# A change to a kernel

A Trainium2 kernel in Tile for eight cores. Each change is traced through the code before it is run; then its result is given, and at the end why.

## The inputs

From the reference program:

~~~python
D_MODEL = 2048
BATCH = 1
SEQ = 256
DEPTH = 1
GRID_W = 64
CTX_LEN = 256
N_MIXERS = 3
CHUNK = 64
EPS = 1e-6
GATE_CLIP = 30.0
FFN_HIDDEN = -(-8 * D_MODEL // (3 * 256)) * 256
HG_DK = 128
HG_HEADS = D_MODEL // HG_DK
HG_KEY_W = HG_HEADS * HG_DK
HG_DV = D_MODEL // HG_HEADS
HG_VAL_W = HG_HEADS * HG_DV
GLA_HEADS = 4
GLA_KEY_W = D_MODEL // 2
GLA_VAL_W = D_MODEL
GLA_DK = GLA_KEY_W // GLA_HEADS
GLA_DV = GLA_VAL_W // GLA_HEADS
GLA_GATE_RANK = 16
GLA_GATE_NORM = 16.0
DN_DK = 128
DN_DV = 128
DN_QK_HEADS = D_MODEL // 128
DN_V_HEADS = 2 * DN_QK_HEADS
DN_KEY_W = DN_QK_HEADS * DN_DK
DN_VAL_W = DN_V_HEADS * DN_DV
DN_QKV_W = 2 * DN_KEY_W + DN_VAL_W
CONV_K = 5
N_HG = (DEPTH + N_MIXERS - 1) // N_MIXERS
N_GLA = (DEPTH + N_MIXERS - 2) // N_MIXERS
N_DN = DEPTH // N_MIXERS
kernel_name = "hybrid_bidir_hgrn2_gla_deltanet_dit"
~~~

The reference program's inputs, by name, type and shape, before any split over the cores:

~~~text
x: bfloat16 [1, 256, 2048]
c: bfloat16 [1, 2048]
ctx: bfloat16 [1, 256, 2048]
c_ctx: bfloat16 [2048]
w_ada: bfloat16 [1, 2048, 12288]
b_ada: bfloat16 [1, 12288]
norm_mix: bfloat16 [1, 2048]
norm_ffn: bfloat16 [1, 2048]
hg_lb_logits: bfloat16 [1, 2048]
hg_w_in: bfloat16 [1, 2048, 6144]
hg_w_f: bfloat16 [1, 2, 2048, 2048]
hg_o_norm: bfloat16 [1, 128]
hg_w_o: bfloat16 [1, 2048, 2048]
gla_w_in: bfloat16 [0, 2048, 6144]
gla_w_g1: bfloat16 [0, 2, 2048, 16]
gla_w_g2: bfloat16 [0, 2, 16, 1024]
gla_b_g: bfloat16 [0, 2, 1024]
gla_o_norm: bfloat16 [0, 512]
gla_w_o: bfloat16 [0, 2048, 2048]
dn_w_in: bfloat16 [0, 2048, 12288]
dn_conv: bfloat16 [0, 5, 8192]
dn_w_b: bfloat16 [0, 2, 2048, 32]
dn_w_a: bfloat16 [0, 2, 2048, 32]
dn_a_log: bfloat16 [0, 2, 32]
dn_dt_bias: bfloat16 [0, 2, 32]
dn_o_norm: bfloat16 [0, 128]
dn_w_o: bfloat16 [0, 4096, 2048]
ffn_w_gate: bfloat16 [1, 2048, 5632]
ffn_w_up: bfloat16 [1, 2048, 5632]
ffn_w_down: bfloat16 [1, 5632, 2048]
final_norm: bfloat16 [2048]
~~~

## The kernel

This version passes the check below.

~~~python
import numpy as np
import concourse.bass as bass
from concourse import mybir
from concourse.bass import ds
from contextlib import ExitStack
F32 = mybir.dt.float32
BF16 = mybir.dt.bfloat16
U8 = mybir.dt.uint8
ACT = mybir.ActivationFunctionType
ALU = mybir.AluOpType
ALL = ("core_a", "core_b", "hbm")
EPS = 1e-6
D = 2048
KT = 16
GROUPS = [list(range(8))]
PIECES = (256, 256, 192)
ROWB = 16
ROWF = 28
ROWO = 30
def input_shard_spec():
    return {
        "hg_w_f": (None, None, None, ALL),
        "hg_w_o": (None, None, ALL),
        "ffn_w_gate": (None, None, ALL),
        "ffn_w_up": (None, None, ALL),
        "ffn_w_down": (None, ALL, None),
    }
def _masks():
    i = np.arange(128)
    s, t = i[:, None], i[None, :]
    m = np.zeros((128, 7, 128), np.uint8)
    for l in range(7):
        m[:, l, :] = ((s >> (l + 1)) == (t >> (l + 1))) & ((s >> l) != (t >> l))
    return m
def kernel(tc, ins, outs):
    nc = tc.nc
    out = outs[0]
    pid = nc.partition_id()
    V, S, G, T, P = nc.vector, nc.scalar, nc.gpsimd, nc.tensor, nc.sync
    E = mybir.EngineType
    def col(g):
        return ds(pid * 256 + g * 2048, 256)
    masks_d = nc.inline_tensor(_masks(), name="lvl_masks")
    ident_d = nc.inline_tensor(np.eye(128, dtype=np.float32), name="ident32")
    def after(dma, op):
        tc.add_manual_dep(dma.ins, op.ins.name, mybir.DependencyInfo(mybir.DependencyClass.Sync, mybir.DependencyReason.DATA), reason="hold the load behind the exchange")
    with ExitStack() as es:
        pool = es.enter_context(tc.sbuf_pool(name="sb", bufs=1))
        ps = es.enter_context(tc.psum_pool(name="ps", bufs=1))
        def at(shape, dt, name, o):
            return pool.tile(shape, dt, name=name, tag=name, offset=o)
        def nbytes(shape, dt):
            n = mybir.dt.size(dt)
            for d in shape[1:]:
                n *= d
            return (n + 31) // 32 * 32
        class Region:
            def __init__(self, start, end):
                self.o, self.end = start, end
            def __call__(self, shape, dt, name):
                o = self.o
                self.o += nbytes(shape, dt)
                assert self.o <= self.end, (name, self.o, self.end)
                return at(shape, dt, name, o)
        def psb(shape, dt, name, tag):
            return ps.tile(shape, dt, name=name, tag=tag, bufs={"big": 4, "tp": 2, "sm": 2}[tag])
        K = 1024
        r1 = 0
        r2 = 41152
        r2end = r2 + 41 * K
        r3 = r2end
        r4 = r3 + 16 * K
        r5 = r4 + 32 * K
        r6 = r5 + 44 * K
        new = Region(r6 + 8 * K, 191 * K)
        R1 = Region(r1, r2)
        wf = [R1([128, 2, 4, 256], BF16, f"wf{i}") for i in range(4)]
        wq = R1([128, KT, 256], BF16, "wq")
        wvg = R1([128, KT, 512], BF16, "wvg")
        R2 = Region(r2, r2end)
        ada01 = [[R2([128, 8, 256], BF16, f"ada01_{g}{i}") for i in range(2)] for g in range(2)]
        r2b = R2.o
        xr = [R2([128, D], BF16, f"xr{j}") for j in range(4)]
        R3 = Region(r3, r4)
        aTc = [R3([128, 4, 256], BF16, f"aTc{i}") for i in range(4)]
        aTl = [R3([128, 4, 256], BF16, f"aTl{i}") for i in range(4)]
        R4 = Region(r4, r5)
        ada = [R4([128, KT, 256], BF16, f"ada{g}") for g in range(4)]
        junk = [at([128, D], BF16, f"junk{i}", r5 + i * 4 * K) for i in range(2)]
        wo = at([128, KT, 256], BF16, "wo", r6)
        vr1 = new([32, 128], BF16, "vr1")
        vr = new([31, 128], BF16, "vr")
        vc1 = new([128, 32], F32, "vc1")
        vc = new([128, 31], F32, "vc")
        sg2 = new([128, 32], F32, "sg2")
        s2 = new([128, KT, 2], BF16, "s2")
        ident32 = new([128, 128], F32, "ident32s")
        ident = new([128, 128], BF16, "ident")
        ones32 = new([128, 128], F32, "ones32")
        inv16 = new([128, 1], BF16, "inv16")
        lvl = new([128, 7, 128], U8, "lvl")
        scr = new([128, 1], F32, "scr")
        sjunk = new([128, 16], F32, "sjunk")
        scr2 = new([128, 1], F32, "scr2")
        mhalf = new([128, 2], F32, "mhalf")
        rows = new([128, 8], F32, "rows")
        modall = new([128, 8, 8], F32, "modall")
        modA = new([128, KT, 2], F32, "modA")
        modB = new([128, KT, 2], F32, "modB")
        ss = [new([128, 2], F32, f"ss{j}") for j in range(2)]
        ssb = [new([128, 2], F32, f"ssb{j}") for j in range(2)]
        xown = new([128, 2, 256], BF16, "xown")
        xT = new([128, 2, 256], BF16, "xT")
        fnb = new([128, 256], F32, "fnb")
        fnr = new([128, 256], BF16, "fnr")
        bcol = new([128, 8], F32, "bcol")
        A4 = new([128, 2], F32, "A4")
        dg5 = new([128, 2, 128], BF16, "dg5")
        hb = [new([128, 2, 128], BF16, f"hb{t}") for t in range(2)]
        man = es.enter_context(tc.manual_schedule(engines={E.PE, E.Activation, E.DVE, E.Pool, E.SP}))
        vc_ctx = ins["ctx"][0].rearrange("(j p) d -> j p d", p=128)
        xl = ins["x"][0].rearrange("(j p) d -> j p d", p=128)
        S.dma_start(out=vr1[0:16, :], in_=ins["c"][0, :].rearrange("(k p) -> k p", p=128))
        S.dma_start(out=vr1[16:32, :], in_=ins["c_ctx"][:].rearrange("(k p) -> k p", p=128))
        S.dma_start(out=ident32[:], in_=ident_d[:, :])
        V.memset(scr[:], 1.0)
        S.activation(scr[:], scr[:], ACT.Sigmoid)
        for j in range(2):
            P.dma_start(out=xr[j][:], in_=vc_ctx[j])
        P.dma_start(out=vr[0:16, :], in_=ins["norm_mix"][0, :].rearrange("(k p) -> k p", p=128))
        P.dma_start(out=vr[ROWO:ROWO + 1, :], in_=ins["hg_o_norm"][0:1, :])
        wa = ins["w_ada"][0].rearrange("(k p) c -> p k c", p=128)
        for g in range(2):
            for i in range(2):
                P.dma_start(out=ada01[g][i][:], in_=wa[:, 8 * i:8 * i + 8, col(g)])
        def load_wf(i):
            return [P.dma_start(out=wf[i][:, d], in_=ins["hg_w_f"][0, d, 512 * i:512 * i + 512, :].rearrange("(k p) c -> p k c", p=128)) for d in range(2)]
        G.memset(scr2[:], 1.0)
        G.memset(mhalf[:], -0.5)
        G.tensor_tensor(scr2[:], scr2[:], mhalf[:, 0:1], ALU.pow)
        for t in range(2):
            G.dma_start(out=vr[ROWB + 6 * t:ROWB + 6 * t + 6, :], in_=ins["b_ada"][0].rearrange("(g r) -> g r", g=6)[:, ds(pid * 256 + t * 128, 128)])
        G.dma_start(out=vr[ROWF:ROWF + 2, :], in_=ins["norm_ffn"][0, col(0)].rearrange("(t p) -> t p", p=128))
        V.memset(ones32[:], 1.0)
        V.memset(inv16[:], 1.0 / D)
        def rsqrt(t):
            G.tensor_tensor(t, t, mhalf[0:t.shape[0], 0:t.shape[1]], ALU.pow)
        def sum8(dst, src, root=True):
            n, w = dst.shape[0], 8 * (src.shape[2] if len(src.shape) == 3 else 1)
            o_, j_ = ones32[0:n, 0:w], sjunk[0:n, 0:w]
            if len(src.shape) == 3:
                o_, j_ = (a.rearrange("p (r c) -> p r c", r=8) for a in (o_, j_))
            V.tensor_tensor_reduce(j_, src, o_, 1.0, EPS, ALU.mult, ALU.add, dst)
            if root:
                rsqrt(dst)
        def columns(dst, src, n):
            p_ = psb([128, n], BF16, "pcol", "tp")
            T.transpose(p_[:], src[:], ident[0:n, 0:n])
            V.tensor_copy(dst[:], p_[:])
        def norm(i):
            def scale(j):
                for hf in range(2):
                    x_ = xr[2 * i + j][:, hf * 1024:hf * 1024 + 1024]
                    op = V.tensor_scalar(x_, x_, ss[i][:, j:j + 1], None, ALU.mult)
                return op
            for j in range(2):
                xa, xb = xr[2 * i + j][:, 0:1024], xr[2 * i + j][:, 1024:2048]
                sj, bj = ss[i][:, j:j + 1], ssb[i][:, j:j + 1]
                V.tensor_tensor_reduce(junk[1][:, 0:1024], xa, xa, 1.0 / D, EPS, ALU.mult, ALU.add, sj)
                S.activation(junk[0][:, 0:1024], xb, ACT.Square, scale=D ** -0.5, accum_out=bj)
                if i == 0 and j == 0:
                    V.tensor_copy(ident[:], ident32[:])
                if i == 0 and j == 1:
                    columns(vc1, vr1, 32)
                    S.activation(sg2[:], vc1[:], ACT.Sigmoid)
                V.tensor_tensor(sj, sj, bj, ALU.add)
                rsqrt(sj)
                if j == 1:
                    scale(0)
                    if i == 0:
                        V.tensor_tensor(s2[:].rearrange("p k w -> p w k"), vc1[:].rearrange("p (w k) -> p w k", w=2), sg2[:].rearrange("p (w k) -> p w k", w=2), ALU.mult)
            return scale(1)
        def transposes(i, j0, pt):
            for kk in range(4):
                k = 4 * i + kk
                for j in range(2):
                    T.transpose(pt[:, kk, j * 128:(j + 1) * 128], xr[j0 + j][:, k * 128:(k + 1) * 128], ident[:])
        def ctx_tile(i):
            pt = psb([128, 4, 256], BF16, "pt", "tp" if i < 2 else "big")
            transposes(i, 0, pt)
            if i % 2 == 0:
                V.tensor_copy(aTc[i][:], pt[:])
            else:
                S.copy(aTc[i][:], pt[:])
        warm = at([128, 512], BF16, "warm", r5 + 16 * K)
        V.memset(warm[:], 0.0)
        def warm_up(n):
            pw = psb([128, 512], F32, "pw", "big")
            for i in range(n):
                T.matmul(pw[:], lhsT=warm[:, 0:128], rhs=warm[:], start=True, stop=True)
        warm_up(12)
        last = norm(0)
        after(load_wf(0)[0], last)
        prc = [psb([128, 2, 2], F32, f"prc{ct}", "sm") for ct in range(2)]
        def prow(g, halves=(0, 1)):
            for i in halves:
                for ct in range(2):
                    for k in range(8 * i, 8 * i + 8):
                        T.matmul(prc[ct][:, g, :], lhsT=ada01[g][i][:, k % 8, ct * 128:(ct + 1) * 128], rhs=s2[:, k, :], start=(k == 0), stop=(k == KT - 1))
        bias = vc[:, ROWB:ROWB + 12].rearrange("p (t g) -> p g t", g=6)
        warm_up(7)
        prow(0, (0,))
        prow(0, (1,))
        warm_up(1)
        ctx_tile(0)
        columns(vc, vr, 31)
        warm_up(1)
        prow(1, (0,))
        ctx_tile(1)
        warm_up(1)
        prow(1, (1,))
        rv = rows[:].rearrange("p (g t w) -> p g t w", g=2, t=2)
        for ct in range(2):
            last = V.tensor_tensor(rv[:, :, ct], prc[ct][:], bias[:, 0:2, ct].unsqueeze(2).to_broadcast([128, 2, 2]), ALU.add)
        ctx_tile(2)
        ctx_tile(3)
        warm_up(2)
        with tc.collective(replica_groups=GROUPS, shared_outs=[modall[:]], sems=1) as cc:
            (recv,) = cc.sems
            n = cc.remote_dma_broadcast_einops(modall[:], rows[:], remote_sem=recv, repeat="R p f -> S p R f")
            cc.wait_inc(recv, n, acquire=[modall[:]])
        after(load_wf(1)[1], last)
        load_wf(2)
        for j in range(2):
            P.dma_start(out=xr[2 + j][:], in_=xl[j])
        load_wf(3)
        wi = ins["hg_w_in"][0].rearrange("(k p) c -> p k c", p=128)
        P.dma_start(out=wq[:], in_=wi[:, :, col(0)])
        P.dma_start(out=wvg[:, :, 0:256], in_=wi[:, :, col(1)])
        P.dma_start(out=wvg[:, :, 256:512], in_=wi[:, :, col(2)])
        P.dma_start(out=xown[:], in_=ins["x"][0].rearrange("(j p) d -> p j d", p=128)[:, :, col(0)])
        P.dma_start(out=lvl[:], in_=masks_d[:, :, :])
        P.dma_start(out=fnr[:], in_=ins["final_norm"][col(0)].unsqueeze(0).to_broadcast([128, 256]))
        for j in range(3):
            P.dma_start(out=ada[j][:], in_=wa[:, :, col(2 + j)])
        P.dma_start(out=wo[:], in_=ins["hg_w_o"][0].rearrange("(k p) c -> p k c", p=128))
        P.dma_start(out=ada[3][:], in_=wa[:, :, col(5)])
        mv = modall[:].rearrange("p r (g t w) -> p r g t w", g=2, t=2)
        mA = modA[:].rearrange("p (r t) w -> p r t w", t=2)
        nmv = vc[:, 0:16].rearrange("p (r t) -> p r t", t=2).unsqueeze(3).to_broadcast([128, 8, 2, 2])
        V.tensor_copy(modB[:].rearrange("p (r t) w -> p r t w", t=2), mv[:, :, 0])
        V.scalar_tensor_tensor(mA, mv[:, :, 1], 1.0, nmv, ALU.add, ALU.mult)
        def modulate(dst, src, k, w, dve):
            a, b = modA[:, k, w:w + 1], modB[:, k, w:w + 1]
            if dve:
                V.tensor_scalar(dst, src, a, b, ALU.mult, ALU.add)
            else:
                S.activation(dst, src, ACT.Identity, bias=b, scale=a)
        B = Region(r2, r2end)
        f = B([128, 4, 512], F32, "f")
        kk_ = B([128, 4, 256], BF16, "k")
        zt = B([128, 2, 256], F32, "zt")
        gx = B([128, 4, 256], F32, "gx")
        assert B.o <= r2b
        pz = [psb([128, 512], F32, f"pz{i}", "big") for i in range(4)]
        def zmm(k, hd, lat):
            hh, d = hd // 2, hd % 2
            a = (aTl if lat else aTc)[k // 4][:, k % 4, :]
            T.matmul(pz[hd][:, lat * 256:lat * 256 + 256], lhsT=wf[k // 4][:, d, k % 4, hh * 128:(hh + 1) * 128], rhs=a, start=(k == 0), stop=(k == KT - 1))
        for k in range(KT):
            a = aTc[k // 4][:, k % 4, :]
            modulate(a, a, k, 1, k % 4 != 3)
            if k < 12:
                for hd in range(4):
                    zmm(k, hd, 0)
        for hd in (0, 2, 1, 3):
            for k in range(12, KT):
                zmm(k, hd, 0)
        norm(1)
        for hd in (0, 2, 1, 3):
            S.copy(f[:, hd, 0:256], pz[hd][:, 0:256])
        def lat_tile(i):
            for hf, tag in enumerate(("tp", "sm")):
                pt = psb([128, 2, 256], BF16, "ptl", tag)
                for kk in range(2):
                    k = 4 * i + 2 * hf + kk
                    for j in range(2):
                        T.transpose(pt[:, kk, j * 128:(j + 1) * 128], xr[2 + j][:, k * 128:(k + 1) * 128], ident[:])
                for kk in range(2):
                    modulate(aTl[i][:, 2 * hf + kk, :], pt[:, kk, :], 4 * i + 2 * hf + kk, 0, hf == 0)
        def zl(i, hh):
            for k in range(4 * i, 4 * i + 4):
                for d in range(2):
                    zmm(k, hh * 2 + d, 1)
        def gates(hh, lat):
            if lat:
                fl = f[:, 2 * hh:2 * hh + 2, 256:512]
                for d in range(2):
                    V.tensor_scalar(zt[:, d, :], pz[2 * hh + d][:, 256:512], 30.0, -30.0, ALU.min, ALU.max)
                for d in range(2):
                    S.activation(fl[:, d, :], zt[:, d, :], ACT.Sigmoid)
                S.activation(Y[hh][:, 0, :], zt[:, 0, :], ACT.Sigmoid, scale=-1.0)
                S.activation(X[hh][:, 1, :], zt[:, 1, :], ACT.Sigmoid, scale=-1.0)
            else:
                z = f[:, 2 * hh:2 * hh + 2, 0:256]
                V.tensor_scalar(z, z, 30.0, -30.0, ALU.min, ALU.max)
                S.activation(kk_[:, 2 * hh:2 * hh + 2, :], z, ACT.Sigmoid, scale=-1.0)
                S.activation(z, z, ACT.Sigmoid)
        lat_tile(0)
        lat_tile(1)
        zl(0, 0)
        lat_tile(2)
        gates(0, 0)
        zl(1, 0)
        lat_tile(3)
        zl(2, 0)
        zl(3, 0)
        B = Region(r2b, r2end)
        qs = B([128, 2, 256], F32, "qs")
        q = B([128, 2, 256], BF16, "q")
        vt = B([128, 4, 256], BF16, "vt")
        gs = B([128, 2, 256], F32, "gs")
        kg = B([128, 4, 256], BF16, "kg")
        kgT = at([128, 4, 2, 128], BF16, "kgT", r2b - 4 * K)
        st = B([128, 4, 128], BF16, "st")
        zer = B([128, 1], F32, "zer")
        X = [B([128, 2, 256], BF16, f"X{h}") for h in range(2)]
        Y = [B([128, 2, 256], BF16, f"Y{h}") for h in range(2)]
        ks = [B([128, 256], BF16, f"ks{h}") for h in range(2)]
        Ad = [B([128, 2, 128], BF16, f"Ad{h}") for h in range(2)]
        Ao = [B([128, 2, 128], BF16, f"Ao{h}") for h in range(2)]
        tots = [[B([128, 2, 256 >> l], F32, f"tot{h}{l}") for l in range(1, 8)] for h in range(2)]
        ss4 = B([128, 2, 2], F32, "ss4")
        sqo = B([128, 128], BF16, "sqo")
        og = [B([128, 2, 128], BF16, f"og{j}") for j in range(2)]
        oT = [B([128, 256], BF16, f"oT{j}") for j in range(2)]
        V.memset(zer[:], 0.0)
        def decay(hd):
            if hd % 2 == 0:
                V.memset(gx[:, hd, 255:256], 1.0)
                V.tensor_tensor_scan(gx[:, hd, 0:255][:, ::-1], f[:, hd, 1:256][:, ::-1], zer[:].to_broadcast([128, 255]), 1.0, ALU.mult, ALU.add)
            else:
                V.memset(gx[:, hd, 0:1], 1.0)
                V.tensor_tensor_scan(gx[:, hd, 1:256], f[:, hd, 0:255], zer[:].to_broadcast([128, 255]), 1.0, ALU.mult, ALU.add)
            G.tensor_tensor(kg[:, hd, :], gx[:, hd, :], kk_[:, hd, :], ALU.mult)
        gates(1, 0)
        decay(0)
        decay(1)
        gates(0, 1)
        decay(2)
        decay(3)
        def tot(h, l):
            if l == 0:
                return f[:, 2 * h:2 * h + 2, 256:512]
            return tots[h][l - 1][:]
        def total(h, l):
            tl = tot(h, l - 1).rearrange("p a (b w) -> p a b w", w=2)
            V.tensor_tensor(tot(h, l), tl[:, :, :, 0], tl[:, :, :, 1], ALU.mult)
        pq = {}
        def qmm(hh, k0, k1):
            if k0 == 0:
                pq[hh] = psb([128, 256], F32, "pq", "sm")
            for k in range(k0, k1):
                T.matmul(pq[hh][:], lhsT=wq[:, k, hh * 128:(hh + 1) * 128], rhs=aTl[k // 4][:, k % 4, :], start=(k == 0), stop=(k == KT - 1))
            if k1 == KT:
                S.activation(qs[:, hh, :], pq[hh][:], ACT.Sigmoid)
                V.scalar_tensor_tensor(q[:, hh, :], pq[hh][:], 128.0 ** -0.5, qs[:, hh, :], ALU.mult, ALU.mult)
        qmm(0, 0, KT)
        def tree_init(h):
            fl = f[:, 2 * h:2 * h + 2, 256:512]
            V.tensor_tensor(X[h][:, 0, :], q[:, h, :], fl[:, 0, :], ALU.mult)
            V.tensor_tensor(Y[h][:, 1, :], q[:, h, :], fl[:, 1, :], ALU.mult)
            V.tensor_tensor(ks[h][:], Y[h][:, 0, :], X[h][:, 1, :], ALU.add)
        def tree_diag(h):
            pd = psb([128, 2, 128], F32, "pl", "tp")
            for j in range(2):
                sl = slice(j * 128, (j + 1) * 128)
                T.matmul(pd[:, j, :], lhsT=ks[h][:, sl], rhs=q[:, h, sl], start=True, stop=True)
            S.copy(Ad[h][:], pd[:])
        def tree_level(h, l):
            H = 1 << l
            nb = 128 // H
            pl = psb([128, 2, 128], F32, "pl", "tp")
            if l < 7:
                for j in range(2):
                    sl = slice(j * 128, (j + 1) * 128)
                    dst = pl[:, j, :].rearrange("p (b w u) -> p b w u", w=2, u=H)
                    rF = X[h][:, 0, sl].rearrange("p (b w u) -> p b w u", w=2, u=H)
                    rB = Y[h][:, 1, sl].rearrange("p (b w u) -> p b w u", w=2, u=H)
                    T.matmul(dst[:, :, 1, :], lhsT=Y[h][:, 0, sl], rhs=rF[:, :, 1, :], start=True, stop=True)
                    T.matmul(dst[:, :, 0, :], lhsT=X[h][:, 1, sl], rhs=rB[:, :, 0, :], start=True, stop=True)
            else:
                T.matmul(pl[:, 0, :], lhsT=Y[h][:, 0, 0:128], rhs=X[h][:, 0, 128:256], start=True, stop=True)
                T.matmul(pl[:, 1, :], lhsT=X[h][:, 1, 128:256], rhs=Y[h][:, 1, 0:128], start=True, stop=True)
            tl = tot(h, l).rearrange("p a (b w) -> p a b w", w=2)
            xv = X[h][:].rearrange("p a (b w u) -> p a b w u", w=2, u=H)[:, :, :, 1, :]
            yv = Y[h][:].rearrange("p a (b w u) -> p a b w u", w=2, u=H)[:, :, :, 0, :]
            G.tensor_tensor(xv, xv, tl[:, :, :, 0:1].to_broadcast([128, 2, nb, H]), ALU.mult)
            V.tensor_tensor(yv, yv, tl[:, :, :, 1:2].to_broadcast([128, 2, nb, H]), ALU.mult)
            if l < 7:
                total(h, l + 1)
            if l < 7:
                V.copy_predicated(Ad[h][:], lvl[:, l:l + 1, :].to_broadcast([128, 2, 128]), pl[:])
            else:
                S.copy(Ao[h][:], pl[:])
        def states_t():
            pk = psb([128, 4, 2, 128], BF16, "pk", "big")
            for hd in range(4):
                for j in range(2):
                    T.transpose(pk[:, hd, j, :], kg[:, hd, j * 128:(j + 1) * 128], ident[:])
            S.copy(kgT[:], pk[:])
        def states():
            pst = psb([128, 4, 128], F32, "pst", "sm")
            for hd in range(4):
                hh = hd // 2
                for j in range(2):
                    T.matmul(pst[:, hd, :], lhsT=kgT[:, hd, j, :], rhs=vt[:, j, hh * 128:(hh + 1) * 128], start=(j == 0), stop=(j == 1))
            S.copy(st[:], pst[:])
        po = {}
        def o_raw(h):
            e = slice(h * 128, (h + 1) * 128)
            p_ = po[h] = psb([128, 2, 128], F32, f"po{h}", "sm")
            for j in range(2):
                sl = slice(j * 128, (j + 1) * 128)
                T.matmul(p_[:, j, :], lhsT=X[h][:, 0, sl], rhs=st[:, 2 * h, :], start=True, stop=False)
                T.matmul(p_[:, j, :], lhsT=Y[h][:, 1, sl], rhs=st[:, 2 * h + 1, :], start=False, stop=False)
                T.matmul(p_[:, j, :], lhsT=Ad[h][:, j, :], rhs=vt[:, 2 + j, e], start=False, stop=False)
                T.matmul(p_[:, j, :], lhsT=Ao[h][:, 1 - j, :], rhs=vt[:, 3 - j, e], start=False, stop=True)
            for j in range(2):
                S.activation(sqo[:], p_[:, j, :], ACT.Square, scale=128.0 ** -0.5, accum_out=ss4[:, j, h:h + 1])
                if h == 1:
                    V.tensor_scalar(ss4[:, j, :], ss4[:, j, :], EPS, None, ALU.add)
                    rsqrt(ss4[:, j, :])
        def o_gate(j):
            for h in range(2):
                V.scalar_tensor_tensor(og[j][:, h, :], po[h][:, j, :], ss4[:, j, h:h + 1], gs[:, j, h * 128:(h + 1) * 128], ALU.mult, ALU.mult)
        def o_out_head(j, h):
            pot = psb([128, 128], BF16, "pot", "tp")
            T.transpose(pot[:], og[j][:, h, :], ident[:])
            S.activation(oT[j][:, h * 128:(h + 1) * 128], pot[:], ACT.Copy, scale=vc[:, ROWO:ROWO + 1])
        tree_init(0)
        stream = [(0.53, lambda k=k: qmm(1, k, k + 4)) for k in range(0, KT, 4)]
        stream += [(0.53, lambda k=k: [zmm(kk, 2 + d, 1) for kk in (k, k + 1) for d in range(2)]) for k in range(0, KT, 2)]
        stream.append((0, lambda: head1_start()))
        def vmm(p_, a, j, cs, k0, k1):
            for k in range(k0, k1):
                T.matmul(p_, lhsT=a[k // 4][:, k % 4, j * 128:(j + 1) * 128], rhs=wvg[:, k, cs], start=(k == 0), stop=(k == KT - 1))
        def projection(a, jj, cs, tag, done):
            hold = {}
            def piece(k0):
                if k0 == 0:
                    hold["p"] = psb([128, 256], F32, "pv", tag)
                vmm(hold["p"][:], a, jj, cs, k0, k0 + 4)
                if k0 == 12:
                    done(hold["p"])
            for k0 in range(0, KT, 4):
                stream.append((0.53, lambda k0=k0: piece(k0)))
        for j in range(2):
            projection(aTc, j, slice(0, 256), "sm", lambda p_, j=j: S.copy(vt[:, j, :], p_[:]))
        def g_done(p_, j):
            S.activation(gs[:, j, :], p_[:], ACT.Silu)
        for j in range(2):
            projection(aTl, j, slice(0, 256), "big", lambda p_, j=j: S.copy(vt[:, 2 + j, :], p_[:]))
        stream.insert(len(stream) - 7, (0.5, lambda: states()))
        projection(aTl, 0, slice(256, 512), "big", lambda p_: g_done(p_, 0))
        stream.insert(len(stream) - 3, (0, lambda: head_done(0)))
        pbc = {}
        def bcmm(g, ct):
            if (g, ct) == (0, 0):
                pbc[0] = pbc[1] = pbc[2] = psb([128, 8], F32, "pbc", "big")
            if (g, ct) == (3, 0):
                pbc[3] = psb([128, 8], F32, "pb5", "sm")
            i = g * 2 + ct
            for k in range(KT):
                T.matmul(pbc[g][:, i:i + 1], lhsT=ada[g][:, k, ct * 128:(ct + 1) * 128], rhs=s2[:, k, 0:1], start=(k == 0), stop=(k == KT - 1))
            if (g, ct) == (2, 1):
                V.tensor_tensor(bcol[:, 0:6].rearrange("p (g t) -> p g t", t=2), pbc[0][:, 0:6].rearrange("p (g t) -> p g t", t=2), bias[:, 2:5], ALU.add)
                V.scalar_tensor_tensor(A4[:], bcol[:, 4:6], 1.0, vc[:, ROWF:ROWF + 2], ALU.add, ALU.mult)
        def own_transposes():
            pxt = psb([128, 2, 256], BF16, "pxt", "big")
            for ct in range(2):
                for j in range(2):
                    T.transpose(pxt[:, ct, j * 128:(j + 1) * 128], xown[:, j, ct * 128:(ct + 1) * 128], ident[:])
            S.copy(xT[:], pxt[:])
        events = [(1.6, 0, lambda: tree_diag(0), 0.13)]
        for l in range(8):
            events.append((2.25 + 1.25 * l + (0.4 if l > 5 else 0), 0, lambda l=l: tree_level(0, l), 0.13))
        events.append((14.2, 2, own_transposes, 0.3))
        for i, e_ in enumerate((9.4, 10.9, 15.0, 16.5)):
            events.append((e_, 2, lambda i=i: bcmm(i // 2, i % 2), 0.4))
        events.sort(key=lambda e: e[0])
        clock = [0.0]
        def head1_start():
            gates(1, 1)
            S.activation(scr[:], scr[:], ACT.Silu)
            b = clock[0]
            events.extend([(b + 1.0, 1, lambda: tree_init(1), 0), (b + 3.5, 0, states_t, 0.5), (b + 2.8, 1, lambda: tree_diag(1), 0.13)])
            for l in range(8):
                events.append((b + 3.1 + 1.2 * l, 1, lambda l=l: tree_level(1, l), 0.13))
            clock.append(b + 3.1 + 1.2 * 8)
            events.sort(key=lambda e: e[0])
        def pop():
            e = events.pop(0)
            e[2]()
            clock[0] += e[3]
        def head_done(h):
            while any(e[1] == h for e in events):
                pop()
            if h == 0:
                o_raw(0)
                events.append((clock[1], 1, lambda: o_raw(1), 0.5))
                events.sort(key=lambda e: e[0])
        def run():
            for dur, fn in stream:
                while events and events[0][0] <= clock[0]:
                    pop()
                fn()
                clock[0] += dur
            stream.clear()
        run()
        head_done(1)
        projection(aTl, 1, slice(256, 512), "big", lambda p_: g_done(p_, 1))
        gup = [[at([128, KT, w], BF16, f"gu{i}{u}", r5 + 32 * sum(PIECES[:i]) * 2 + u * 32 * w)[:] for u in range(2)] for i, w in enumerate(PIECES[:2])]
        gu2 = at([128, KT, 2 * PIECES[2]], BF16, "gu2", r5 + 32 * 1024)
        gup.append([gu2[:, :, 0:128], gu2[:, :, 256:384]])
        def load_gu(i, us=(0, 1)):
            c0 = sum(PIECES[:i])
            r = []
            for u in us:
                n = ("ffn_w_gate", "ffn_w_up")[u]
                src = ins[n][0].rearrange("(k p) c -> p k c", p=128)[:, :, c0:c0 + PIECES[i]]
                if i == 2:
                    if u == 0:
                        r.append(P.dma_start(out=gu2[:, :, 0:192], in_=src))
                    else:
                        r.append(P.dma_start(out=gu2[:, :, 192:256], in_=src[:, :, 128:192]))
                        r.append(P.dma_start(out=gu2[:, :, 256:384], in_=src[:, :, 0:128]))
                    continue
                for hf in range(2):
                    r.append(P.dma_start(out=gup[i][u][:, 8 * hf:8 * hf + 8], in_=src[:, 8 * hf:8 * hf + 8]))
            return r
        wd = [at([128, 6, 512], BF16, f"wd{c}", 16576 + c * 6144) for c in range(4)]
        def load_wd(c):
            sl = slice(c * 512, c * 512 + 512)
            return [P.dma_start(out=wd[c][:, 0:5, :], in_=ins["ffn_w_down"][0, 0:640, sl].rearrange("(k p) c -> p k c", p=128)),
                    P.dma_start(out=wd[c][0:64, 5, :], in_=ins["ffn_w_down"][0, 640:704, sl])]
        load_gu(0)
        load_gu(1, (0,))
        oall = [at([128, 8, 128], BF16, f"oall{i}", r1 + 2 * i * K) for i in range(4)]
        hallf = [at([128, 8, w], F32, f"hall{i}", r1 + 8 * K + o) for i, (w, o) in enumerate(((65, 0), (66, 2080), (131, 4192)))]
        hall = [t_[:].bitcast(BF16) for t_ in hallf]
        B = Region(r2, r2 + 16 * K)
        payf = [B([128, w], F32, f"pay{i}") for i, w in enumerate((65, 66, 131))]
        sqh = [B([128, 2, 128], BF16, f"sqh{t}") for t in range(2)]
        with tc.collective(replica_groups=GROUPS, shared_outs=[t_[:] for t_ in oall + hallf], sems=7) as cc:
            sems = list(cc.sems)
            def keep_warm(n):
                pw = psb([128, 512], F32, "pw", "tp")
                for i in range(n):
                    T.matmul(pw[:], lhsT=ident[:], rhs=xT[:].rearrange("p c t -> p (c t)"), start=True, stop=True)
            def cast_o(i, src):
                n = cc.remote_dma_broadcast_einops(oall[i][:], src, remote_sem=sems[i], repeat="R p f -> S p R f")
                cc.wait_inc(sems[i], n, acquire=[oall[i][:]])
            def send_o(j):
                for h in range(2):
                    o_out_head(j, h)
                    cast_o(2 * j + h, oT[j][:, h * 128:(h + 1) * 128])
            o_gate(0)
            late = stream[2:]
            del stream[2:]
            run()
            send_o(0)
            stream.extend(late)
            run()
            o_gate(1)
            while events:
                pop()
            bcmm(2, 0)
            bcmm(2, 1)
            for t_ in payf:
                V.memset(t_[:], 0.0)
            payb = [t_[:].bitcast(BF16) for t_ in payf]
            pay = [[payb[0], payb[1]], [payb[2], payb[2][:, 130:260]]]
            for ct in range(2):
                V.tensor_copy(pay[0][ct][:, 128:129], bcol[:, 2 + ct:3 + ct])
            py = [[psb([128, 128], F32, f"py{t}{ct}", "big") for ct in range(2)] for t in range(2)]
            def ymm(t, ct, i0=0, i1=KT):
                for n in range(i0, i1):
                    i = 2 * (n % 8) + n // 8
                    T.matmul(py[t][ct][:], lhsT=wo[:, i, ct * 128:(ct + 1) * 128], rhs=oall[2 * t + i % 2][:, i // 2, :], start=(n == 0), stop=(n == KT - 1))
            def h_chain(t, ct):
                V.scalar_tensor_tensor(hb[t][:, ct, :], py[t][ct][:], bcol[:, ct:ct + 1], xT[:, ct, t * 128:(t + 1) * 128], ALU.mult, ALU.add)
                S.activation(sqh[t][:, ct, :], hb[t][:, ct, :], ACT.Square)
                V.tensor_scalar(pay[t][ct][:, 0:128], hb[t][:, ct, :], A4[:, ct:ct + 1], None, ALU.mult)
            def h_sumsq(t, dst):
                pss = psb([128, 1], F32, "pss", "sm")
                for ct in range(2):
                    T.matmul(pss[:], lhsT=sqh[t][:, ct, :], rhs=inv16[:], start=(ct == 0), stop=(ct == 1))
                return V.tensor_copy(dst, pss[:])
            def h_send(i):
                n = cc.remote_dma_broadcast_einops(hallf[i][:], payf[i][:], remote_sem=sems[4 + i], repeat="R p f -> S p R f")
                cc.wait_inc(sems[4 + i], n, acquire=[hallf[i][:]])
            ymm(0, 0, 0, 8)
            send_o(1)
            ymm(0, 1, 0, 8)
            ymm(0, 0, 8, KT)
            h_chain(0, 0)
            h_send(0)
            ymm(0, 1, 8, KT)
            h_chain(0, 1)
            bcmm(3, 0)
            bcmm(3, 1)
            h_sumsq(0, payf[1][:, 65:66])
            h_send(1)
            ymm(1, 0)
            h_chain(1, 0)
            ymm(1, 1)
            h_chain(1, 1)
            sst = [B([128, 1], F32, f"sst{t}") for t in range(2)]
            dg = B([128, 2, 128], F32, "dg")
            R = B([128, 2, 128], F32, "R")
            def scale_row(t):
                sum8(sst[t][:], hallf[1 + t][:, :, 65 + 65 * t])
                V.tensor_scalar(dg[:, t, :], ident32[:], sst[t][:], None, ALU.mult)
            def scale_row2(t):
                pR = psb([128, 128], F32, "pR", "sm")
                T.matmul(pR[:], lhsT=ones32[:], rhs=dg[:, t, :], start=True, stop=True)
                S.copy(R[:, t, :], pR[:])
            F = Region(r2b, r2end)
            act = F([128, 6, 256], BF16, "act")
            gr = [F([128, 2, 128], F32, f"gr{i}") for i in range(2)]
            ur = [F([128, 2, 128], F32, f"ur{i}") for i in range(2)]
            sg = [F([128, 2, 128], F32, f"sg{i}") for i in range(2)]
            bb = [F([128, 2], F32, f"bb{i}") for i in range(2)]
            pgu = {}
            def gumm(m, u, t, cts=(0, 1)):
                if t == 0 and cts[0] == 0:
                    pgu[m, u, 0] = pgu[m, u, 1] = psb([128, 2, 130], F32, f"pgu{u}", "big")
                if m == 4 and t == 1:
                    pgu[m, u, 1] = psb([128, 2, 130], F32, f"pgu{u}", "tp")
                n = 129 if t == 0 else 128
                for k in [2 * r + ct for ct in cts for r in range(8)]:
                    a = hall[k % 2][:, k // 2, 0:n] if t == 0 else hall[2][:, k // 2, (k % 2) * 130:(k % 2) * 130 + n]
                    w = gu2[:, k, 128:256] if m == 5 else gup[m // 2][u][:, k, (m % 2) * 128:(m % 2) * 128 + 128]
                    T.matmul(pgu[m, u, t][:, t, 0:n], lhsT=w, rhs=a, start=(k == 0), stop=(k == KT - 1))
            def gupost(m, ts=(0, 1)):
                M = 128 if m < 5 else 64
                b = m % 2
                t0, t1 = ts[0], ts[-1] + 1
                g_, u_ = (pgu[m, 0, t0][0:M], pgu[m, 1, t0][0:M]) if m < 5 else (pgu[m, 0, 0][0:64], pgu[m, 0, 0][64:128])
                if t0 == 0:
                    V.tensor_copy(bb[b][0:M, 0:1], g_[:, 0, 128:129])
                    V.tensor_copy(bb[b][0:M, 1:2], u_[:, 0, 128:129])
                g__, u__, s__ = gr[b][0:M, t0:t1], ur[b][0:M, t0:t1], sg[b][0:M, t0:t1]
                V.tensor_tensor(g__, g_[:, t0:t1, 0:128], R[0:M, t0:t1], ALU.mult)
                S.activation(s__, g__, ACT.Silu, bias=bb[b][0:M, 0:1])
                V.tensor_tensor(u__, u_[:, t0:t1, 0:128], R[0:M, t0:t1], ALU.mult)
                V.scalar_tensor_tensor(act[0:M, m, t0 * 128:t1 * 128].rearrange("p (t x) -> p t x", x=128), u__, bb[b][0:M, 1:2], s__, ALU.add, ALU.mult)
            for m in range(2):
                for u in range(2):
                    gumm(m, u, 0, (0,))
                if m == 0:
                    last = h_sumsq(1, payf[2][:, 130:131])
                    h_send(2)
            scale_row(0)
            for m in range(2):
                for u in range(2):
                    gumm(m, u, 0, (1,))
            scale_row(1)
        for q_ in load_gu(1, (1,)) + load_gu(2):
            after(q_, last)
        scale_row2(0)
        gumm(0, 0, 1)
        gumm(0, 1, 1)
        scale_row2(1)
        for c in range(4):
            G.memset(wd[c][64:128, 5, :], 0.0)
            load_wd(c)
        gupost(0)
        gumm(1, 0, 1)
        gumm(1, 1, 1)
        gupost(1)
        V.tensor_tensor(bcol[:, 6:8], pbc[3][:, 6:8], bias[:, 5], ALU.add)
        for ct in range(2):
            V.tensor_scalar(dg5[:, ct, :], ident32[:], bcol[:, 6 + ct:7 + ct], None, ALU.mult)
        V.memset(act[64:128, 5, :], 0.0)
        V.tensor_copy(fnb[:], fnr[:])
        for m in (2, 3, 5):
            for u in range(1 if m == 5 else 2):
                gumm(m, u, 0)
                gumm(m, u, 1)
            gupost(m)
        for t in range(2):
            gumm(4, 0, t)
            gumm(4, 1, t)
            gupost(4, (t,))
        TP = ((0, 128), (128, 80), (208, 48))
        got = [at([128, 8, 2 * n], BF16, f"got{i}", r3 + int(o * K)) for i, ((_, n), o) in enumerate(zip(TP, (0, 4, 6.5)))]
        fallf = [at([n, 8, 130], F32, f"fall{i}", o) for i, ((_, n), o) in enumerate(zip(TP, (r3 + 8 * K, r4, r4 + 5 * K)))]
        fall = [t_[:].bitcast(BF16) for t_ in fallf]
        res = [at([n, 8, 256], BF16, f"res{i}", r4 + (10 + 4 * i) * K) for i, (_, n) in enumerate(TP)]
        finf = [F([n, 130], F32, f"fin{i}") for i, (_, n) in enumerate(TP)]
        sf = [F([n, 1], F32, f"sf{i}") for i, (_, n) in enumerate(TP)]
        part = [F([128, 8, 2, n], BF16, f"part{i}") for i, (_, n) in enumerate(TP)]
        junk2 = F([128, 256], BF16, "junk2")
        sum0 = F([128, 128], BF16, "sum0")
        for t_ in finf:
            V.memset(t_[:], 0.0)
        MS = (0, 1, 2, 3, 5, 4)
        def dmm(p_, t, c, i, m):
            o, n = TP[t]
            T.matmul(p_, lhsT=wd[c][:, m, i * 128:(i + 1) * 128], rhs=act[:, m, o:o + n], start=(m == MS[0]), stop=(m == MS[-1]))
        def down(t, c):
            n = TP[t][1]
            if (t, c) == (2, 3):
                for hf in range(2):
                    pdn = psb([128, 2, n], F32, "pdn", "big")
                    for i in range(2):
                        for m in MS:
                            dmm(pdn[:, i, :], t, c, 2 * hf + i, m)
                    (V.tensor_copy if hf == 0 else S.copy)(part[t][:, 2 * c + hf], pdn[:])
                return
            pdn = psb([128, 4, n], F32, "pdn", "big")
            for i in range(4):
                for m in MS:
                    dmm(pdn[:, i, :], t, c, i, m)
            o_ = part[t][:, 2 * c:2 * c + 2].rearrange("p s i x -> p (s i) x")
            (S.copy if c % 2 == 0 else V.tensor_copy)(o_, pdn[:])
        with tc.collective(replica_groups=GROUPS, shared_outs=[t_[:] for t_ in got + fallf], sems=6) as cc:
            sems = list(cc.sems)
            def reduce_send(t):
                n = cc.remote_dma_broadcast_einops(got[t][:], part[t][:].rearrange("p s i x -> p s (i x)"), remote_sem=sems[t], rearrange="R p S f -> S p R f")
                cc.wait_inc(sems[t], n, acquire=[got[t][:]])
            def reduce_sum(t):
                o, n = TP[t]
                pr = [psb([n, 128], F32, f"pr{ct}", "sm" if t != 1 else "tp") for ct in range(2)]
                for ct in range(2):
                    T.matmul(pr[ct][:], lhsT=hb[o // 128][:, ct, o % 128:o % 128 + n], rhs=ident[:], start=True, stop=False)
                for ct in ((1, 0) if t == 0 else (0, 1)):
                    sl = slice(ct * n, (ct + 1) * n)
                    parts = [sum0[:]] if (t, ct) == (0, 0) else [got[t][:, r, sl] for r in range(8)]
                    for a in parts:
                        T.matmul(pr[ct][:], lhsT=a, rhs=dg5[:, ct, :], start=False, stop=(a is parts[-1]))
                fb = finf[t][:].bitcast(BF16)
                for ct in ((1, 0) if t == 0 else (0, 1)):
                    sl = slice(ct * 128, ct * 128 + 128)
                    S.activation(junk2[0:n, sl], pr[ct][:], ACT.Square, scale=D ** -0.5, accum_out=finf[t][:, 128 + ct:129 + ct])
                    op = V.tensor_tensor(fb[:, sl], pr[ct][:], fnb[0:n, sl], ALU.mult)
                n_ = cc.remote_dma_broadcast_einops(fallf[t][:], finf[t][:], remote_sem=sems[3 + t], repeat="R p f -> S p R f")
                cc.wait_inc(sems[3 + t], n_, acquire=[fallf[t][:]])
                return op
            def final_scale(t):
                sum8(sf[t][:], fallf[t][:, :, 128:130], False)
                S.activation(sf[t][:], sf[t][:], ACT.Sqrt)
                V.reciprocal(sf[t][:], sf[t][:])
            def final_mul(t, c=6):
                V.tensor_scalar(res[t][:, 0:c], fall[t][:, 0:c, 0:256], sf[t][:], None, ALU.mult)
                S.activation(res[t][:, c:8], fall[t][:, c:8, 0:256], ACT.Copy, scale=sf[t][:])
            def store(t, a, b, eng):
                o, n = TP[t]
                return eng.dma_start(out=out[0, o:o + n, a * 256:b * 256], in_=res[t][:, a:b].rearrange("p r c -> p (r c)"))
            for c in range(4):
                down(0, c)
            reduce_send(0)
            S.activation(scr[:], ones32[:, 0:1], ACT.Sqrt)
            for c in range(4):
                if c == 3:
                    with nc.allow_low_precision("the sum is rounded once, like the partials"):
                        V.tensor_reduce(sum0[:], got[0][:, :, 0:128].rearrange("p r f -> p f r"), mybir.AxisListType.X, ALU.add)
                down(1, c)
            reduce_send(1)
            reduce_sum(0)
            for c in range(4):
                down(2, c)
            reduce_send(2)
            final_scale(0)
            reduce_sum(1)
            final_mul(0)
            last = reduce_sum(2)
            after(store(0, 0, 8, P), last)
            final_scale(1)
            final_mul(1)
            store(1, 0, 8, P)
            final_scale(2)
            final_mul(2)
            store(2, 0, 6, P)
            store(2, 6, 8, S)
~~~

## The check

Each version is built for the chip and then run in the instruction-level simulator with its race detector on. The run must end, and the outputs must be finite and agree with the reference within bounds. A version can fail by a data race, a semaphore race, a deadlock, NaN or inf, wrong values, a read of memory that it has not written, or a refusal by the build. The simulator fills memory that was never written with NaN and refuses most reads of bytes that still belong to an earlier tile. Tile gives a tile its slot at its first write; tiles of one tag take their slots in the order in which the code first writes them, while other ready work may be reordered; a deadlock over slots is found when the kernel is built.

## Change 1, to the kernel above

~~~diff
--- before.py
+++ after.py
@@ -98,6 +98,7 @@
         ident = new([128, 128], BF16, "ident")
         ones32 = new([128, 128], F32, "ones32")
         inv16 = new([128, 1], BF16, "inv16")
+        ones16 = new([128, 128], BF16, "ones16")
         lvl = new([128, 7, 128], U8, "lvl")
         scr = new([128, 1], F32, "scr")
         sjunk = new([128, 16], F32, "sjunk")
@@ -143,6 +144,7 @@
         G.dma_start(out=vr[ROWF:ROWF + 2, :], in_=ins["norm_ffn"][0, col(0)].rearrange("(t p) -> t p", p=128))
         V.memset(ones32[:], 1.0)
         V.memset(inv16[:], 1.0 / D)
+        V.memset(ones16[:], 1.0)
         def rsqrt(t):
             G.tensor_tensor(t, t, mhalf[0:t.shape[0], 0:t.shape[1]], ALU.pow)
         def sum8(dst, src, root=True):
@@ -484,7 +486,7 @@
             S.copy(xT[:], pxt[:])
         events = [(1.6, 0, lambda: tree_diag(0), 0.13)]
         for l in range(8):
-            events.append((2.25 + 1.25 * l + (0.4 if l > 5 else 0), 0, lambda l=l: tree_level(0, l), 0.13))
+            events.append((2.25 + 1.25 * l + (0.3 if l > 6 else 0), 0, lambda l=l: tree_level(0, l), 0.13))
         events.append((14.2, 2, own_transposes, 0.3))
         for i, e_ in enumerate((9.4, 10.9, 15.0, 16.5)):
             events.append((e_, 2, lambda i=i: bcmm(i // 2, i % 2), 0.4))
@@ -494,10 +496,10 @@
             gates(1, 1)
             S.activation(scr[:], scr[:], ACT.Silu)
             b = clock[0]
-            events.extend([(b + 1.0, 1, lambda: tree_init(1), 0), (b + 3.5, 0, states_t, 0.5), (b + 2.8, 1, lambda: tree_diag(1), 0.13)])
+            events.extend([(b + 1.6, 1, lambda: tree_init(1), 0), (b + 3.5, 0, states_t, 0.5), (b + 3.3, 1, lambda: tree_diag(1), 0.13)])
             for l in range(8):
-                events.append((b + 3.1 + 1.2 * l, 1, lambda l=l: tree_level(1, l), 0.13))
-            clock.append(b + 3.1 + 1.2 * 8)
+                events.append((b + 3.8 + 1.2 * l, 1, lambda l=l: tree_level(1, l), 0.13))
+            clock.append(b + 3.8 + 1.2 * 8)
             events.sort(key=lambda e: e[0])
         def pop():
             e = events.pop(0)
@@ -617,14 +619,16 @@
             ymm(1, 1)
             h_chain(1, 1)
             sst = [B([128, 1], F32, f"sst{t}") for t in range(2)]
-            dg = B([128, 2, 128], F32, "dg")
+            dg = B([128, 2, 2, 128], BF16, "dg")
             R = B([128, 2, 128], F32, "R")
             def scale_row(t):
                 sum8(sst[t][:], hallf[1 + t][:, :, 65 + 65 * t])
-                V.tensor_scalar(dg[:, t, :], ident32[:], sst[t][:], None, ALU.mult)
+                V.tensor_scalar(dg[:, t, 0], ident32[:], sst[t][:], None, ALU.mult)
+                V.scalar_tensor_tensor(dg[:, t, 1], ident32[:], sst[t][:], dg[:, t, 0], ALU.mult, ALU.subtract)
             def scale_row2(t):
                 pR = psb([128, 128], F32, "pR", "sm")
-                T.matmul(pR[:], lhsT=ones32[:], rhs=dg[:, t, :], start=True, stop=True)
+                for i in range(2):
+                    T.matmul(pR[:], lhsT=ones16[:], rhs=dg[:, t, i], start=(i == 0), stop=(i == 1))
                 S.copy(R[:, t, :], pR[:])
             F = Region(r2b, r2end)
             act = F([128, 6, 256], BF16, "act")
@@ -731,18 +735,22 @@
             def reduce_send(t):
                 n = cc.remote_dma_broadcast_einops(got[t][:], part[t][:].rearrange("p s i x -> p s (i x)"), remote_sem=sems[t], rearrange="R p S f -> S p R f")
                 cc.wait_inc(sems[t], n, acquire=[got[t][:]])
+            def vector_sum(t):
+                n = TP[t][1]
+                with nc.allow_low_precision("the sum is rounded once, like the partials"):
+                    V.tensor_reduce(sum0[:, 0:n], got[t][:, :, 0:n].rearrange("p r f -> p f r"), mybir.AxisListType.X, ALU.add)
             def reduce_sum(t):
                 o, n = TP[t]
                 pr = [psb([n, 128], F32, f"pr{ct}", "sm" if t != 1 else "tp") for ct in range(2)]
                 for ct in range(2):
                     T.matmul(pr[ct][:], lhsT=hb[o // 128][:, ct, o % 128:o % 128 + n], rhs=ident[:], start=True, stop=False)
-                for ct in ((1, 0) if t == 0 else (0, 1)):
+                for ct in ((1, 0) if t != 1 else (0, 1)):
                     sl = slice(ct * n, (ct + 1) * n)
-                    parts = [sum0[:]] if (t, ct) == (0, 0) else [got[t][:, r, sl] for r in range(8)]
+                    parts = [sum0[:, 0:n]] if t != 1 and ct == 0 else [got[t][:, r, sl] for r in range(8)]
                     for a in parts:
                         T.matmul(pr[ct][:], lhsT=a, rhs=dg5[:, ct, :], start=False, stop=(a is parts[-1]))
                 fb = finf[t][:].bitcast(BF16)
-                for ct in ((1, 0) if t == 0 else (0, 1)):
+                for ct in ((1, 0) if t != 1 else (0, 1)):
                     sl = slice(ct * 128, ct * 128 + 128)
                     S.activation(junk2[0:n, sl], pr[ct][:], ACT.Square, scale=D ** -0.5, accum_out=finf[t][:, 128 + ct:129 + ct])
                     op = V.tensor_tensor(fb[:, sl], pr[ct][:], fnb[0:n, sl], ALU.mult)
@@ -765,8 +773,7 @@
             S.activation(scr[:], ones32[:, 0:1], ACT.Sqrt)
             for c in range(4):
                 if c == 3:
-                    with nc.allow_low_precision("the sum is rounded once, like the partials"):
-                        V.tensor_reduce(sum0[:], got[0][:, :, 0:128].rearrange("p r f -> p f r"), mybir.AxisListType.X, ALU.add)
+                    vector_sum(0)
                 down(1, c)
             reduce_send(1)
             reduce_sum(0)
@@ -775,8 +782,9 @@
             reduce_send(2)
             final_scale(0)
             reduce_sum(1)
+            vector_sum(2)
+            last = reduce_sum(2)
             final_mul(0)
-            last = reduce_sum(2)
             after(store(0, 0, 8, P), last)
             final_scale(1)
             final_mul(1)
~~~

### Trace

1. Hunks in the diff's order.
   - New SBUF tile `ones16`, [128,128] BF16, in Region `new`, placed before `lvl`.
   - `V.memset(ones16[:], 1.0)` in the preamble.
   - Head 0 event times: level 6 goes from 10.15 to 9.75, level 7 from 11.4 to 11.3.
   - `head1_start`: `tree_init(1)`, `tree_diag(1)` and the levels move later; `clock[1]` moves with them; `states_t` stays at b+3.5. PSUM tags touched: tp, sm, big.
   - `dg` becomes [128,2,2,128] BF16; `scale_row` writes two halves; `scale_row2` runs two accumulating matmuls into `pR` (tag sm).
   - New `vector_sum(t)` writes `sum0[:, 0:n]`; `reduce_sum` uses `sum0` for t=2 as well, with ct order (1,0).
   - The inline reduce becomes `vector_sum(0)`.
   - The tail calls `vector_sum(2)` and `reduce_sum(2)` before `final_mul(0)`.

2. Does `new` still fit? r2end = 41152+41984 = 83136, r4 = 99520, r5 = 132288, r6 = 177344. The region starts at 185536 and ends at 195584, which is 10048 bytes. The tiles up to `inv16` are 256+256+128+128+128+64+512+256+512+32 = 2272. `ones16` adds 256, giving 2528. `lvl` 896 gives 3424; scr, sjunk, scr2, mhalf and rows add 192, giving 3616. modall, modA and modB add 512, giving 4128; ss and ssb add 128, giving 4256. xown, xT and fnb add 3072, giving 7328; fnr 512, bcol 32, A4 32, dg5 512 and hb 1024 end at 9440. The assertion holds with 608 bytes spare.

3. Who writes `ones16` before it is read? `V.memset(ones16[:], 1.0)` covers all 128x128, and the only reader is `scale_row2`, far later. Tile tracks that dependency. `wo` ends at r6+8K, exactly where `new` begins, so nothing overlays the tile.

4. Event order, by hand. The four `qmm(1)` pieces bring the clock to 2.12. `tree_diag(0)` and levels 0 to 3 pop among the eight zmm pieces, and `head1_start` runs at about b = 7.01. Whether level 0 pops at 2.25 exactly depends on float rounding, but either choice gives this same total.
   - New times: init1 8.61, diag1 10.31, states_t 10.51, head 1 levels 10.81+1.2l, `clock[1]` 20.41.
   - Context pieces: L0_4 pops before c0.1; L0_5 and init1 before c0.3 (clock 8.86, then 9.39).
   - bc00 at 9.4 misses 9.39, so c1.0 runs to 9.92. Before c1.1 then pop bc00, L0_6, diag1, states_t, L1_0, bc01 and L0_7, reaching 11.74.

5. Does every producer still precede its consumer? L0_6 runs `total(0, 7)` before L0_7 reads `tot(0,7)`. `tree_init(1)` follows `gates(1, 1)`, which writes Y[1][:,0] and X[1][:,1], and `qmm(1, 12, 16)`, which writes q[:,1]. `tree_diag(1)` follows `tree_init(1)`, and L1_0, which patches `Ad[1]`, follows diag1's `S.copy(Ad[h][:], pd[:])`.
   `states()` sits after the first piece of latent v0, at clock about 14.12, while `states_t` popped before c1.1. So kgT is written first, and vt[:,0..1] is done at c1.3.

6. Late part of the stream: L1_2 before v0.0; own_transposes, L1_3 and bc10 before v0.2; L1_4 before v0.3; bc11 and L1_5 before v1.0; L1_6 before v1.2; L1_7 before g0.0 (clock then 20.11). `head_done(0)` finds no tag-0 event left and runs `o_raw(0)`, with vt complete at v1.3 and Ao[0] from L0_7. `o_raw(1)` at 20.41 pops before g0.2, after L1_7 wrote Ao[1]. `o_gate(0)` comes after that, so both columns of ss4 exist.

7. Can the new order starve a PSUM slot? The pz tiles (big, 4) have their last reads in `gates(1, 1)`, ahead of bc00. `pbc` then holds one big slot until `bcmm(2, 1)`. pk, pv and pxt share three, and each is read by a Scalar instruction issued before a further reuse needs it: pk by `S.copy(kgT...)`, and pxt by `S.copy(xT...)` while v0's pv is open. At most pbc, one pv and one transient are open together.
   For tp, the burst L0_6, diag1, L1_0, L0_7 takes two slots in turn, and each pl is drained by an instruction written in its own level, before the next allocation. For sm, c1 is open during the burst and no event in it takes sm. Every release therefore lies earlier in program order than the write that needs it, and no cycle forms. The py tiles still come after `bcmm(2, 1)`.

8. The `dg` tile: 2·2·128·2 = 1024 bytes, equal to the old 2·128·4, so `R` and what follows keep their offsets. `dg[:, t, 0]` is bf16(s·I). The second instruction computes (ident32·sst) − dg0, the rounding residue, in fp32 inside the engine. The Trainium skill's VectorE page gives fp32 internal compute and [P,1] scalars. All operands start at partition 0, so the quadrant hang does not arise. dg0 is read back by the same engine; that page warns a same-engine read-after-write needs a wait, and Tile inserts it from its tracked dependency.

9. Are the two matmuls a correct accumulation group? `start=(i == 0), stop=(i == 1)` puts the first-matmul flag on the first only, both cover the same 128x128 output, and pR owns its bank. This matches the Trainium skill's PSUM page: clear and overwrite, then add. Column n sums to s_hi+s_lo, with error near 2^-17 relative. Both operands are BF16. R's values are sound.

10. `vector_sum(2)`: got[2] is [128,8,96]; `[:, :, 0:48]` rearranged gives [128,48,8], reduced on X to sum0[:,0:48]. `reduce_send` lays out f as (i x), so columns 0:48 are ct=0, matching sl for ct=0. The low-precision permission now sits inside the function. For t=0, n=128 reproduces the old call.

11. Could `sum0` be overwritten while `reduce_sum(0)` still reads it? That matmul comes earlier in the code and Tile orders the write after it. got[2] is acquired by `cc.wait_inc(sems[t], n, acquire=[got[t][:]])` before `vector_sum(2)`; a Vector read of an acquired tile has the same form as the one on got[0]. The wait's inner code is left out.

12. `reduce_sum(2)`: pr tiles are [48,128]. For ct=1, eight got slices of 48:96 accumulate and the last has stop; for ct=0, parts has one element, so `a is parts[-1]` is true. Each ct starts with the hb matmul, in a separate bank. The sm slots from `reduce_sum(0)` were drained by its own Square and multiply.

13. Tail order: `final_mul(0)` now follows `reduce_sum(2)`. It reads fallf[0], acquired in `reduce_sum(0)`, and sf[0] from `final_scale(0)`. The store waits on `last`, an earlier Vector instruction, so no backward edge exists. Across cores, got[2] was sent before anyone waits for it, so the earlier stall on it ends. Rounding ct=0 of tile 2 once to BF16 is the size of a partial's own rounding.

14. Weighing: no fault was found. The riskiest access is the Vector read of got[2] into the reused `sum0`, closed by the `acquire=[got[t][:]]` line and Tile's ordering on `sum0`. Next is the reshuffled events, closed by `states_t` popping before `states()`. The forecast is that it passes.

Verdict before the run: it passes the check (chance of passing: 92 in 100).

### Result

The version passed the check.

## Why change 1 passed

A near version read memory that it had not written, or went out of bounds:

~~~text
concourse.bass_interp.WorkerFailure: Worker process crashed during simulation: 1 (exit code 1), 2 (exit code 1), 3 (exit code 1), 4 (exit code 1), 5 (exit code 1), 6 (exit code 1), 7 (exit code 1), 8 (exit code 1)
Worker 1 raised RuntimeError: Attempt to read data for sbuf tensor dg_1306 (id: 134) accessed memory that's potentially conflicting with
- f_382 (line 51, id: 69)
(The other workers' errors are in this exception's `raised`, and on stderr.)
~~~

From that version to this one:

~~~diff
--- before.py
+++ after.py
@@ -625,5 +625,5 @@
                 sum8(sst[t][:], hallf[1 + t][:, :, 65 + 65 * t])
                 V.tensor_scalar(dg[:, t, 0], ident32[:], sst[t][:], None, ALU.mult)
-            V.scalar_tensor_tensor(dg[:, t, 1], ident32[:], sst[t][:], dg[:, t, 0], ALU.mult, ALU.subtract)
+                V.scalar_tensor_tensor(dg[:, t, 1], ident32[:], sst[t][:], dg[:, t, 0], ALU.mult, ALU.subtract)
             def scale_row2(t):
                 pR = psb([128, 128], F32, "pR", "sm")
~~~

The easiest place to break was the residue line of the rebuilt `dg`. `dg` is now `B([128, 2, 2, 128], BF16, "dg")` in Region `r2`, over bytes that the tile `f` held earlier. `scale_row2` reads both halves, `rhs=dg[:, t, i]` for i = 0 and 1, so each half must be written for each t before that matmul.

Inside `scale_row(t)` the pair holds: `V.tensor_scalar(dg[:, t, 0], ...)` writes half 0, and `V.scalar_tensor_tensor(dg[:, t, 1], ..., dg[:, t, 0], ...)` reads it and writes half 1, once per call. `scale_row(0)` and `scale_row(1)` both run before `scale_row2(0)`.

In the near version the second line stands one level out, after the function's body. There it runs once, when the definitions are executed, before any `scale_row` call. With Python's names, t is then whatever the enclosing code left, so `dg[:, t, 0]` is read before its first write. The message fits: a read of `dg_1306` met bytes still counted as `f_382`'s. The rule, from the check's text and the message, is that most reads of bytes that still belong to an earlier tile are refused, this one among them. Here the indentation keeps write before read.

On a chip. No chip run of this version is shown, and a pass in the simulator leaves that open.

The trace in hindsight. Steps 1 and 8 decided it: step 1 put the writes of both halves in `scale_row`, and step 8 had the residue read back the first half, though neither asked which earlier tile's bytes `dg` covers. Step 4 stands: `tree_diag(0)` pops at 2.12 and brings the clock to 2.25, just where level 0 is due, and b comes out the same either way. Three more sums recount: 9440 bytes against 10048, b about 7.01, `clock[1]` 20.41. Step 6 is false in its placements, because it leaves out the 0.5 that `states()` adds to the clock: own_transposes, L1_3 and bc10 pop before v0.1, L1_4 before v0.2, bc11 and L1_5 before v0.3, L1_6 before v1.1 and L1_7 before v1.3, and `o_raw(1)` pops before g0.1 with the clock at 20.61. Its conclusion stands, since L1_7 still precedes `o_raw(1)` and vt is still complete before `o_raw(0)`. Step 11 leaned on the inner code of `wait_inc`, left out; the settled fact is that later reads of `acquire=` buffers wait for the count, which closes it.

To carry over. When a tile is split into halves that a later matmul reads, check that each half is written inside the function called per index, by indentation, before the first read, especially where the tile reuses an earlier tile's bytes.
